# A change to a kernel

A Trainium2 kernel in raw Bass. Each change is traced through the code before it is run; then its result is given, and at the end why.

## The inputs

From the reference program:

~~~python
D_MODEL = 1024
BATCH = 1
SEQ = 256
DEPTH = 2
CTX_LEN = 256
GRID_W = 64
N_HEADS = 8
HEAD_DIM = 64
ATT_W = N_HEADS * HEAD_DIM
WIN_ROWS = 8
WIN_COLS = 16
HY_W = 512
HY_ORDER = 2
HY_SHORT = 3
HY_EMB = 33
HY_BANDS = (HY_EMB - 1) // 2
HY_FILT = 64
HY_DECAY_TARGET = 1e-2
HY_FAST_PCT = 0.3
HY_SLOW_PCT = 1.5
HY_MAX_DECAY = math.log(HY_DECAY_TARGET) / HY_FAST_PCT
HY_MIN_DECAY = math.log(HY_DECAY_TARGET) / HY_SLOW_PCT
HY_DECAY_SHIFT = 0.05
PROJ_W = 3 * ATT_W + 3 * HY_W + 2 * D_MODEL
D_FF = 2816
N_EXPERTS = 8
TOP_K = 2
N_DENSE = (DEPTH + 1) // 2
N_MOE = DEPTH // 2
N_MOD = 6
EPS = 1e-6
kernel_name = "hybrid_na_hyena_moe_dit_block"
_drawn_inputs = setup_inputs
def setup_inputs(seed: int = 0) -> dict:
    key = jax.random.key(seed)
    ks = jax.random.split(key, 32)
    f32 = jnp.float32
    def nrm(k, shape, s):
        return s * jax.random.normal(k, shape, f32)
    D = D_MODEL
    return {
        'x': nrm(ks[0], (BATCH, SEQ, D), 1.0),
        'c': nrm(ks[1], (BATCH, D), 1.0),
        'ctx': nrm(ks[2], (BATCH, CTX_LEN, D), 1.0),
        'c_ctx': nrm(ks[3], (D,), 1.0),
        'w_mod': nrm(ks[4], (DEPTH, D, N_MOD * D), 0.5 * D ** -0.5),
        'b_mod': nrm(ks[5], (DEPTH, N_MOD * D), 0.02),
        'norm1_g': 1.0 + nrm(ks[6], (DEPTH, D), 0.02),
        'norm2_g': 1.0 + nrm(ks[7], (DEPTH, D), 0.02),
        'w_in': nrm(ks[8], (DEPTH, D, PROJ_W), D ** -0.5),
        'rpb': nrm(ks[9], (DEPTH, N_HEADS, 2 * WIN_ROWS - 1, 2 * WIN_COLS - 1), 0.1),
        'hy_conv_w': nrm(ks[10], (DEPTH, HY_SHORT, 3 * HY_W), HY_SHORT ** -0.5),
        'hy_conv_b': nrm(ks[11], (DEPTH, 3 * HY_W), 0.02),
        'hy_w1': nrm(ks[12], (DEPTH, HY_EMB, HY_FILT), HY_EMB ** -0.5),
        'hy_b1': nrm(ks[13], (DEPTH, HY_FILT), 0.1),
        'hy_w2': nrm(ks[14], (DEPTH, HY_FILT, HY_FILT), HY_FILT ** -0.5),
        'hy_b2': nrm(ks[15], (DEPTH, HY_FILT), 0.1),
        'hy_w3': nrm(ks[16], (DEPTH, HY_FILT, HY_ORDER * HY_W), 0.05 * HY_FILT ** -0.5),
        'hy_freq': 1.0 + nrm(ks[17], (DEPTH, 2, HY_FILT), 0.02),
        'hy_bias': nrm(ks[18], (DEPTH, HY_ORDER, HY_W), 0.5),
        'w_pa': nrm(ks[19], (DEPTH, ATT_W, D), ATT_W ** -0.5),
        'w_pb': nrm(ks[20], (DEPTH, HY_W, D), HY_W ** -0.5),
        'w_o': nrm(ks[21], (DEPTH, D, D), D ** -0.5),
        'ffn_w1': nrm(ks[22], (N_DENSE, D, D_FF), D ** -0.5),
        'ffn_w3': nrm(ks[23], (N_DENSE, D, D_FF), D ** -0.5),
        'ffn_w2': nrm(ks[24], (N_DENSE, D_FF, D), D_FF ** -0.5),
        'moe_router': nrm(ks[25], (N_MOE, D, N_EXPERTS), D ** -0.5),
        'moe_w1': nrm(ks[26], (N_MOE, N_EXPERTS, D, D_FF), D ** -0.5),
        'moe_w3': nrm(ks[27], (N_MOE, N_EXPERTS, D, D_FF), D ** -0.5),
        'moe_w2': nrm(ks[28], (N_MOE, N_EXPERTS, D_FF, D), D_FF ** -0.5),
        'final_g': 1.0 + nrm(ks[29], (D,), 0.02),
    }
def setup_inputs(seed=0):
    import zlib
    import numpy as np
    out = dict(_drawn_inputs(seed))
    spreads = {}
    factors = {'norm1_g': 6.966,
     'norm2_g': 15.917,
     'rpb': 48.185,
     'hy_conv_b': 8.0,
     'hy_b1': 3.435,
     'hy_b2': 2.899,
     'hy_freq': 8.0,
     'final_g': 8.87}
    for name, (base, spread) in spreads.items():
        noise = np.random.default_rng([zlib.crc32(name.encode()), seed]).standard_normal(out[name].shape)
        drawn = base * np.exp(spread * noise) if base else spread * noise
        out[name] = __import__('jax').numpy.asarray(drawn.astype(out[name].dtype))
    for name, factor in factors.items():
        out[name] = (out[name] * factor).astype(out[name].dtype)
    return out
~~~

## The kernel

This version passes the check below. Parts that the changes do not touch are left out, as marked.

~~~python
import math
from contextlib import ExitStack
import numpy as np
import concourse.bass as bass
from concourse import mybir
F32 = mybir.dt.float32
R32 = mybir.dt.float32r
U32 = mybir.dt.uint32
ALU = mybir.AluOpType
ACT = mybir.ActivationFunctionType
AX = mybir.AxisListType.X
P = 128
D = 1024
DK = D // P
L = 256
TOK = 2 * L
# ... lines 17 to 25 left out
BLK = 256
# ... lines 27 to 37 left out
SMALL = (("cc", 2 * DK), ("ident", P), ("b_mod", 96), ("norm1_g", 2 * DK), ("norm2_g", 2 * DK),
# ... lines 39 to 42 left out
MOD_U, U_U, QKV_U, MERGE_U, WO_U, UP_U, DOWN_U = 24, 6, 6, 16, 4, 22, 16
MRING = 4
# ... lines 45 to 50 stand in the diff
CAP, GRP = 96, 32
ROUNDS = 3
FF_W = (256, 256, 192)
UNIT_KB = 8
SLOTS_KB = (48, 56, 64, 72, 80, 88, 96, 108, 116, 163, 171, 0, 8, 16)
# ... lines 56 to 80 left out
def build(nc, t, out):
    base, n_units = unit_bases()
    top = ExitStack()
    with top:
        def sem(name):
            return top.enter_context(nc.semaphore(name))
        def sb(stack, name, shape, dt=F32):
            return stack.enter_context(nc.sbuf_tensor(name, shape, dt))
        X = sb(top, "x_residual", [P, DK, TOK])
# ... lines 90 to 95 left out
        ident = part_of("ident")
# ... lines 97 to 104 left out
        ones = sb(top, "ones", [P, P])
        eps = sb(top, "eps", [P, 1])
        unused = sb(top, "unused", [P, 1])
        svec = sb(top, "svec", [P, DK, P // MRING])
# ... lines 109 to 113 left out
        sq = sb(top, "squares", [P, 2, TOK])
        act1 = sb(top, "filter_act", [P, L])
        PS = top.enter_context(nc.psum_tensor("psum", [P, 8, 512], F32))
# ... lines 117 to 121 left out
        mring = sb(m1, "mod_units", [P, MRING, 2048])
# ... lines 123 to 141 left out
        def mod_rows(l, i):
            return mrow if l or 2 <= i < LATE_TRIP else mrow0[:]
# ... lines 144 to 187 left out
        ering = [at(f"expert_units{n}", kb, [P, 2048]) for n, kb in enumerate(SLOTS_KB)]
# ... lines 189 to 223 left out
        evac = sem("evac")
        dve_chain = sem("dve_chain")
# ... lines 226 to 231 stand in the diff
        setup_done = sem("setup_done")
        f_pe, f_po, f_ac, f_dv = (sem("f_" + s) for s in ("pe", "po", "ac", "dv"))
        n_sq, n_pe, n_rt = sem("n_sq"), sem("n_pe"), sem("n_rt")
# ... lines 235 to 257 left out
        z_d, z_yh, z_yl, z_c = (sem("z_" + s) for s in ("down", "yh", "yl", "copy"))
        e_y0, e_y3, e_yh, e_yl = (sem("e_" + s) for s in ("y0", "y3", "yh", "yl"))
# ... lines 260 to 265 stand in the diff
                return mslots_late[n][:]
            if n < MRING - 1:
                return mslots[n][:]
            return mslot1[:] if i == 1 else mslot2[:]
# ... lines 270 to 280 left out
        pooled = [0, 6, 6, 6, 0, 0]
        adds_before = [sum(c - 1 for c in pooled[:q] if c) for q in range(6)]
# ... lines 283 to 292 left out
            return sum(GATHER_STEPS) * g + sum(GATHER_STEPS[:i])
        def gather_out(i, j):
# ... lines 295 to 300 stand in the diff
            return PS[:, bank + r // 2, r % 2 * BLK:r % 2 * BLK + w]
        block = top.enter_context(nc.Block())
        @block.sync
        def _(sp):
            def load(u, s, dst, src):
                sp.dma_start(dst, src).then_inc(raw_in[s], 16)
            def free(u):
                if not isinstance(u, int) or u >= 2:
                    sp.wait_ge(lo_done, u - 1)
# ... lines 310 to 313 left out
            def mod_load(i, n):
                into = m0_in if i else m_in
                sp.dma_start(mslot(0, i, n), unit(t["w_mod"][0], MRING * i + n)).then_inc(into[n], 16)
            for l in range(2):
                b = base[l]
                if l == 0:
                    sp.dma_start(mlp[:], t["mlp"]).then_inc(mlp_in, 16)
                    sp.dma_start(X[:, 0:4, :], t["x_all"][:, 0:4, :]).then_inc(x_in[0], 16)
                    sp.dma_start(X[:, 4:DK, :], t["x_all"][:, 4:DK, :]).then_inc(x_in[1], 16)
                    sp.dma_start(fw3s[0], t["hy_w3"]).then_inc(tap_in[0], 16)
                    sp.dma_start(decays[0][:], t["decay"]).then_inc(tap_in[0], 16)
                    sp.dma_start(dftks[0][:], t["dftk"]).then_inc(tap_in[0], 16)
                    for i in range(2):
                        for n in range(MRING):
# ... lines 328 to 330 left out
                    for u in range(2, U_U):
                        for n in range(MRING if u < LATE_TRIP else 0):
                            sp.wait_ge(md_pe, MRING * (u - 1) + n + 1)
                            if u == 2 and n == MRING - 1:
                                sp.wait_ge(f_dv, 4)
# ... lines 336 to 338 left out
                else:
                    with sp.Fori(0, U_U // 2) as i:
                        for s in range(2):
                            free(b["u"] + 2 * i + s)
                            sp.wait_ge(n_pe, 8 * 2 + pooled[2])
                            load(0, s, raw[:, s, :], unit(t["w_in"][l], 2 * i + (OFF_U // BLK + s)))
                with sp.Fori(0, QKV_U // 2) as i:
# ... lines 346 to 354 left out
                for n in range(WO_U):
                    if n == 2 and l == 0:
                        sp.wait_ge(unit_done, b["wo"])
                        sp.wait_ge(m_sum, 4)
                        for m in range(MRING):
                            mod_load(LATE_TRIP, m)
                    free(b["wo"] + n)
                    load(0, n % 2, raw[:, n % 2, :], unit(t["w_o"][l], n))
                if l == 0:
                    with sp.Fori(0, NB) as i:
# ... lines 365 to 370 left out
                            load(0, s, raw[:, s, 0:11 * P], unit(t["ffn_w2"], 2 * i + s))
                    with sp.Fori(0, DK) as i:
# ... lines 373 to 384 stand in the diff
                        if kind == "down":
                            into, src = ering[n % RING][:], t["moe_w2"][e, 4 * r + u]
                        elif r < 2:
                            into, src = ering[n % RING][:], t["moe_" + kind][e, 4 * r + u]
                        else:
                            into, src = ering[n % RING][:, 0:8 * FF_W[2]], t["moe_" + kind + "_rest"][e, u]
                        sp.dma_start(into, src).then_inc(e_in[n % RING], 16)
            experts(0)
            sp.wait_ge(flag_ready, 1)
            with sp.If(sp.value_load(overi[0:1, 0:1], min_val=0, max_val=1) == 1):
                experts(1)
                experts(2)
            for i in range(4):
                sp.wait_ge(o_ready, 2 * i + 2)
                sp.dma_start(out[2 * i * P:(2 * i + 2) * P].rearrange("(k p) t -> p k t", p=P),
                             X[:, 2 * i:2 * i + 2, L:TOK]).then_inc(out_done, 16)
            sp.wait_ge(out_done, 64)
        @block.gpsimd
        def _(pool):
# ... lines 404 to 409 left out
            def square_add(q, k):
                c0 = norm_c0[q]
                pool.wait_ge(n_sq, 8 * q + k + 1)
                if k == 1 and q > 1:
                    pool.wait_ge(n_pe, 8 * q)
                if k > 1:
                    pool.wait_ge(n_add, adds_before[q] + k - 1)
                one = sq[:, 0, c0:TOK] if k == 1 else square_sum(q)
                nc.gpsimd.tensor_tensor(square_sum(q), one, sq[:, k % 2, c0:TOK], ALU.add).then_inc(n_add, 1)
            def mod1_loads(i):
                for n in range(MRING):
                    pool.wait_ge(md_pe, MOD_U + MRING * i + n - MRING + 1)
                    load(mring[:, n, :], t["w_mod"][1][MRING * i + n], m1_in[n])
            for l in range(2):
                if l == 1:
                    load(decays[1][:], t["decay"], tap_in[1])
# ... lines 426 to 438 stand in the diff
                pool.wait_ge(y_lo, (2 if l == 0 else 3))
                load(mask[:], t["mask"], bias_in)
                load(bias[:], t["rpb"][l], bias_in)
                for k in range(1, pooled[2 * l + 1]):
                    square_add(2 * l + 1, k)
# ... lines 444 to 447 left out
        def _(act):
            A = nc.scalar.activation
            def hi(u, s, half, n=2048):
# ... lines 451 to 453 left out
                A(WH[:, s, 0:n], raw[:, s, 0:n], ACT.Copy).then_inc(hi_done, 1)
            def gate_hi(u, i, j):
# ... lines 456 to 461 left out
                A(to, of, ACT.Copy).then_inc(hi_done if j else half_hi, 1)
            def ahead_loop(b, i, stride, n):
                u0 = b + n + 2
# ... lines 465 to 470 stand in the diff
                    act.wait_ge(n_pe, 8 * q + k - 1)
                slot = k % 2
                A(sq[:, slot, c0:TOK], X[:, k, c0:TOK], ACT.Square).then_inc(n_sq, 1)
            def root_table():
                A(unused[:], eps[:, 0:1], ACT.Sqrt)
            def norm_root(q):
                c0 = norm_c0[q]
                act.wait_ge(n_pe, 8 * q + 8)
                A(rs[:, c0:TOK], PS[:, 0 if q >= 4 else 7, c0:TOK], ACT.Sqrt, bias=eps[:, 0:1], scale=1.0 / D).then_inc(n_rt, 1)
            def norm_hi(q, shift, hh, first=0, count=2 * DK):
# ... lines 481 to 483 left out
                for j in range(first, min(first + count, len(todo))):
# ... lines 485 to 488 left out
                    A(dst, sq[:, it % 2, 0:L], ACT.Identity,
                      bias=mod[:, mb + k, s:s + 1]).then_inc(n_hi, 1)
            def spectrum_out(l, q):
                act.wait_ge(f_pe, 11 * l + 4 + q)
                A(spec[:, q // 5, q % 5, :], PS[:, spectrum_bank(l, q), :], ACT.Copy).then_inc(f_ac, 1)
            def filter_arg(j):
                act.wait_ge(f_pe, j + 1)
                A(arg[:, j, :], PS[:, 6, 0:L], ACT.Identity, bias=mlp[:, FB_AT + 2 * j:FB_AT + 2 * j + 1]).then_inc(f_ac, 1)
            def filter_sine(j):
                act.wait_ge(f_po, j + 1)
                A((act0, act1)[j][:], arg[:, j, :], ACT.Sin).then_inc(f_ac, 1)
            conv_items = 0
            att_n = att_q = 0
            for l in range(2):
                b = base[l]
                c0 = 0 if l == 0 else L
                if l == 0:
# ... lines 506 to 516 left out
                    A(svec[:, :, 0:2], cvec, ACT.Silu).then_inc(s_ready, 1)
# ... lines 518 to 556 left out
                for o in range(2):
                    for s in range(l, 2):
# ... lines 559 to 567 left out
                        if o == 1:
                            act.wait_ge(y_z, n + 1)
                            A(OHH[:, :, s * L:(s + 1) * L], zt[:, :, :], ACT.Copy).then_inc(y_hi, 1)
# ... lines 571 to 576 left out
                A(V[:, 2:4, :], PS[:, 2:4, :], ACT.Copy).then_inc(evac, 1)
# ... lines 578 to 581 left out
                def probs_out(m):
# ... lines 583 to 586 left out
                    A(PTS[n // 2 % 2][:, n % 2, 0:width], PS[:, 6, 0:width], ACT.Copy).then_inc(a_pt, 1)
# ... lines 588 to 591 left out
                for m in range(len(steps) + 4):
# ... lines 593 to 596 left out
                    if r == sig_at and i < 4:
                        act.wait_ge(unit_done, b["merge"] + 2 * i + 1)
                        act.wait_ge(g_part, 4 * l + i)
                        A(sq[:, :, c0:TOK], PS[:, 0:2, c0:TOK], ACT.Tanh, scale=0.5).then_inc(g_sig, 1)
# ... lines 601 to 614 left out
                for i in range(4):
# ... lines 616 to 625 left out
                    A(sg[:, :, c0:TOK], PS[:, bank:bank + 2, c0:TOK], ACT.Tanh, scale=0.5).then_inc(m_sig, 1)
                    merge_hi(8 + 2 * i + 3)
                    act.wait_ge(m_sum, 4 * l + i + 1)
                    A(MH[:, 2 * i:2 * i + 2, c0:TOK], sg[:, :, c0:TOK], ACT.Identity, scale=0.5).then_inc(m_hi, 1)
# ... lines 630 to 638 left out
                if l == 0:
                    norm_hi(1, SHIFT2, HH)
                    act.nop().then_inc(up_silu, 1)
                    with act.Fori(0, NB) as i:
# ... lines 643 to 645 left out
                        A(sq[:, :, :], PS[:, 0:2, :], ACT.Silu).then_inc(up_silu, 1)
                        ahead_loop(b["up"], i, 2, 1)
                        act.wait_ge(up_mid, i + 2)
                        A(MDH[:, bass.ds(2 * i, 2), :], sq[:, :, :], ACT.Copy).then_inc(up_hi, 1)
# ... lines 650 to 660 left out
            def tokens_hi(hf):
                for c in range(2):
                    act.wait_ge(h_tr, 2 * hf + c + 1)
                    A(HTH[:, c, hf * 512:(hf + 1) * 512], PS[:, HTB[2 * hf + c], :], ACT.Copy).then_inc(h_ev, 1)
# ... lines 665 to 667 left out
            A(gt[:, :, 1:2], gt[:, :, 0:1], ACT.Exp).then_inc(r_ev, 1)
            def experts(g):
                def gathered(i):
                    for j in range(0, GATHER_STEPS[i], 2):
                        act.wait_ge(g_pe, gather_steps_before(g, i) + j + 1)
                        A(*gather_out(i, j), ACT.Copy).then_inc(g_act, 1)
                def silu(e, r):
# ... lines 675 to 678 left out
                    A(sil[:, :, 0:FF_W[r]], up_out(0, FF_W[r]), ACT.Silu).then_inc(e_silu, 1)
                def turned(e, r):
# ... lines 681 to 688 left out
                    A(midT[:, 3, :].rearrange("p (r j) -> p r j", r=ROUNDS), of[:, :, CAP:P], ACT.Copy).then_inc(e_t0, 1)
                def product_out(e):
# ... lines 691 to 695 left out
                    A(YO[0:CAP, 0:3 * BLK].rearrange("p (r f) -> p r f", r=3), up_out(4, BLK)[0:CAP], ACT.Copy).then_inc(e_y0, 1)
                def weighted(e):
# ... lines 698 to 702 left out
                    A(YH[0:CAP, :], YO[0:CAP, :], ACT.Identity, scale=wslot[0:CAP, e:e + 1]).then_inc(e_yh, 1)
                def last_weighted():
# ... lines 705 to 708 left out
                    A(YH[0:CAP, 0:2 * BLK], PS[0:CAP, 4, :], ACT.Identity, scale=w).then_inc(z_yh, 1)
                    act.wait_ge(e_use, done_at(g, e, "down", 2))
                    A(YH[0:CAP, 2 * BLK:3 * BLK], PS[0:CAP, 5, 0:BLK], ACT.Identity, scale=w).then_inc(z_yh, 1)
                    act.wait_ge(z_c, g + 1)
                    A(YH[0:CAP, 3 * BLK:D], YO[0:CAP, 3 * BLK:D], ACT.Identity, scale=w).then_inc(z_yh, 1)
                def scatter_turned():
                    for q in range(4):
                        act.wait_ge(p_tr, 4 * g + q + 1)
                        A(selT[0:CAP, 2 * q:2 * q + 2, :], PS[0:CAP, 6 + q % 2, :].rearrange("p (e t) -> p e t", e=2), ACT.Copy).then_inc(p_selT, 1)
                    act.wait_ge(p_wpe, g + 1)
                    A(wslot[0:CAP, :], PS[0:CAP, 7, 0:NE], ACT.Copy).then_inc(p_w, 1)
# ... lines 720 to 734 left out
                turned(NE - 1, 2)
# ... lines 736 to 750 left out
        def _(dve):
            V_ = nc.vector
            TT, TS, STT = V_.tensor_tensor, V_.tensor_scalar, V_.scalar_tensor_tensor
# ... lines 754 to 767 left out
            def gate_lo(u, i, j):
# ... lines 769 to 772 left out
                low, of, high = (w.rearrange("p (k j f) -> p k j f", j=2, f=P)[:, :, j, :]
                                 for w in (WL[:, 0, :], raw[:, 0, :], WH[:, 0, :].bitcast(F32)))
# ... lines 775 to 785 stand in the diff
            def mod_both(l, i):
                mod_row(l, i)
                mod_out(l, i)
            def norm_reciprocal(q):
                c0 = norm_c0[q]
                dve.wait_ge(n_rt, q + 1)
                link(V_.reciprocal(rs[:, c0:TOK], rs[:, c0:TOK]))
            def norm_lo(q, shift, scale, hh, hl):
# ... lines 794 to 797 left out
                def low(j):
# ... lines 799 to 802 left out
                    STT(hl[:, k, dst], sq[:, it % 2, 0:L], mod[:, mb + k, s:s + 1],
                        hh[:, k, dst].bitcast(F32), ALU.add, ALU.subtract).then_inc(n_lo, 1)
                for j, (k, s) in enumerate(todo):
# ... lines 806 to 808 left out
                    STT(sq[:, it % 2, 0:L], X[:, k, s * L:(s + 1) * L], scale[:, k, s:s + 1],
# ... lines 810 to 814 left out
            V_.memset(ones[:], 1.0).then_inc(setup_done, 1)
            V_.memset(svec[:], 0.0).then_inc(setup_done, 1)
            V_.memset(eps[:], EPS).then_inc(setup_done, 1)
# ... lines 818 to 821 left out
            for l in range(2):
# ... lines 823 to 836 left out
                if l == 0:
# ... lines 838 to 845 left out
                    dve.wait_ge(md_out, 2)
# ... lines 847 to 873 left out
                if l == 0:
                    dve.wait_ge(md_out, LATE_TRIP)
# ... lines 876 to 922 left out
                def v_out(half):
                    dve.wait_ge(unit_done, b["qkv"] + QKV_U)
                    dve.wait_ge(y_lo, conv_c)
                    V_.tensor_copy(V[:, 2 * half:2 * half + 2, :], PS[:, 2 * half:2 * half + 2, :]).then_inc(evac, 1)
# ... lines 927 to 941 left out
                for m in range(len(steps) + 4):
# ... lines 943 to 974 left out
                    if r == 0 and 1 <= i <= 4:
                        dve.wait_ge(g_sig, 4 * l + i)
                        dve.wait_ge(unit_done, b["merge"] + 2 * i)
                        STT(part[:, 2 * i - 2:2 * i, c0:TOK], sq[:, :, c0:TOK], 1.0, PS[:, 2:4, c0:TOK], ALU.add, ALU.mult).then_inc(g_part, 1)
# ... lines 979 to 1000 left out
                for n in range(WO_U):
                    dve.wait_ge(unit_done, b["wo"] + n + 1)
                    for j in range(2):
                        for s in range(l, 2):
                            m = 2 * n + j
                            cols = slice(s * L, (s + 1) * L)
                            last = STT(X[:, m, cols], PS[:, 2 * (n % 2) + j, cols], mod[:, MCH * l + GATE1 * DK + m, s:s + 1],
                                       X[:, m, cols], ALU.mult, ALU.add)
# ... lines 1009 to 1012 left out
                if l == 0:
# ... lines 1014 to 1016 left out
                    mod_both(0, LATE_TRIP)
                    with dve.Fori(0, NB) as i:
# ... lines 1019 to 1022 left out
                        TT(sq[:, :, :], sq[:, :, :], PS[:, 2:4, :], ALU.mult).then_inc(up_mid, 1)
                        dve.wait_ge(up_hi, i + 1)
                        TT(MDL[:, bass.ds(2 * i, 2), :], sq[:, :, :], MDH[:, bass.ds(2 * i, 2), :].bitcast(F32),
# ... lines 1026 to 1035 stand in the diff
                        dve.wait_ge(unit_done, b["down"] + 2 * m + 2)
                        for s in range(2):
                            cols = slice(s * L, (s + 1) * L)
                            last = STT(X[:, m, cols], PS[:, m % 2, cols], mod[:, GATE2 * DK + m, s:s + 1],
# ... lines 1040 to 1048 stand in the diff
                    TT(HTL[:, c, hf * 512:(hf + 1) * 512], PS[:, HTB[2 * hf + c], :],
                       HTH[:, c, hf * 512:(hf + 1) * 512].bitcast(F32), ALU.subtract).then_inc(h_lo, 1)
# ... lines 1051 to 1054 left out
            link(V_.tensor_copy(logits[:], PS[:, 4:6, 0:NE]))
            for c in range(2):
                last = V_.max(tv[:, c, :], logits[:, c, :])
            link(last)
            for c in range(2):
                last = V_.max_index(ti[:, c, :], tv[:, c, :], logits[:, c, :])
            link(last)
            link(V_.tensor_copy(tif[:], ti[:]))
# ... lines 1063 to 1065 left out
            TT(msk[:], oh[:, :, 0, :], oh[:, :, 1, :], ALU.add).then_inc(r_mask, 1)
            TT(gt[:, :, 0:1], tv[:, :, 1:2], tv[:, :, 0:1], ALU.subtract).then_inc(r_top, 1)
            dve.wait_ge(r_mask, 1)
            link(TS(rank[:], msk[:], -1000.0, 1000.0, ALU.mult, ALU.add))
            tokens_lo(0)
            dve.wait_ge(r_rank, 1)
            link(TT(rank[:], rank[:], PS[:, 5, 0:2 * NE].rearrange("p (c e) -> p c e", c=2), ALU.add))
            def gate_weights():
                dve.wait_ge(r_ev, 1)
                link(TS(gt[:, :, 2:3], gt[:, :, 1:2], 1.0, None, ALU.add))
                link(V_.reciprocal(gt[:, :, 2:3], gt[:, :, 2:3]))
# ... lines 1077 to 1079 left out
            def overflow():
                dve.wait_ge(r_cnt, 1)
                link(V_.tensor_reduce(over[:, 0:1], PS[:, 4, 0:NE], AX, ALU.max))
                TS(overi[:, 0:1], over[:, 0:1], CAP + 0.5, None, ALU.is_gt).then_inc(flag_ready, 1)
                dve.wait_ge(flag_ready, 1)
            def experts(g):
                def gathered(i):
                    for j in range(1, GATHER_STEPS[i], 2):
                        dve.wait_ge(g_pe, gather_steps_before(g, i) + j + 1)
                        V_.tensor_copy(*gather_out(i, j)).then_inc(g_dve, 1)
# ... lines 1090 to 1097 left out
                def turned(e, r):
# ... lines 1099 to 1102 left out
                    elif e:
                        dve.wait_ge(e_use, done_at(g, e - 1, "down", 2))
                    if r == 2:
                        V_.tensor_copy(midT[:, 4:6, :], PS[:, 7, 0:2 * CAP].rearrange("p (t j) -> p t j", t=2)).then_inc(e_t1, 1)
                    else:
                        of = PS[:, 7, 0:ROUNDS * P].rearrange("p (r j) -> p r j", r=ROUNDS)
                        V_.tensor_copy(midT[:, 4:7, :], of[:, :, 0:CAP])
                        V_.tensor_copy(midT[:, 7, :].rearrange("p (r j) -> p r j", r=ROUNDS), of[:, :, CAP:P]).then_inc(e_t1, 1)
                def weighted(e):
# ... lines 1112 to 1114 left out
                    elif g:
                        dve.wait_ge(z_yl, 4 * g)
                    for r in range(ROUNDS):
                        last = V_.tensor_copy(YO[GRP * r:GRP * (r + 1), 3 * BLK:D], part_out(4, r, BLK)[CAP:P, :])
# ... lines 1119 to 1121 left out
                def scattered(e, rs_):
                    for r in rs_:
                        dve.wait_ge(sc_pe, 4 * (NE * g + e) + r + 1)
                        for j in range(2):
                            f = 2 * r + j
                            ins = STT(X[:, f, L:TOK], PS[:, scatter_bank(e, r), j * L:(j + 1) * L], mod[:, MCH + GATE2 * DK + f, 1:2],
                                      X[:, f, L:TOK], ALU.mult, ALU.add)
                        ins.then_inc(sc_ev, 1)
                def last_weighted():
# ... lines 1131 to 1134 left out
                    def fourth(r):
                        return V_.tensor_copy(YO[GRP * r:GRP * (r + 1), 3 * BLK:D], part_out(4, r, BLK)[CAP:P, :])
# ... lines 1137 to 1153 left out
                for i in range(NE // 2):
# ... lines 1155 to 1157 left out
                    if i == 0:
                        if g == 0:
# ... lines 1160 to 1165 stand in the diff
                    if e:
                        turned(e - 1, 2)
# ... lines 1168 to 1170 left out
                    turned(e, 0)
# ... lines 1172 to 1175 left out
                    turned(e, 1)
# ... lines 1177 to 1179 left out
                turned(NE - 1, 2)
# ... lines 1181 to 1187 left out
            link(V_.reciprocal(rs[:, L:TOK], rs[:, L:TOK]))
            for k in range(DK):
                STT(X[:, k, L:TOK], X[:, k, L:TOK], gf[:, k:k + 1], rs[:, L:TOK], ALU.mult, ALU.mult).then_inc(o_ready, 1)
        @block.tensor
        def _(pe):
            MM, TR = nc.tensor.matmul, nc.tensor.transpose
            def mm3(o, wh, wl, xh, xl, first, last):
                MM(o, wh, xh, start=first, stop=False)
                MM(o, wh, xl, start=False, stop=False)
                return MM(o, wl, xh, start=False, stop=last)
# ... lines 1198 to 1209 left out
            def norm_sums(q, ks=range(DK)):
                c0 = norm_c0[q]
                for k in ks:
                    if k < pooled[q] - 1:
                        continue
                    if k == pooled[q] - 1:
                        pe.wait_ge(n_add, adds_before[q] + pooled[q] - 1)
# ... lines 1217 to 1236 stand in the diff
            def mod_turn(l, i):
                pe.wait_ge(md_row, MTRIPS * l + i + 1)
# ... lines 1239 to 1245 stand in the diff
                for k in range(DK):
                    pe.wait_ge(n_lo, items_before[q] + per * (k + 1))
# ... lines 1248 to 1251 left out
            def hyena_inputs(l):
                for n in range(U_U):
# ... lines 1254 to 1260 left out
                    if l == 0 and 1 <= n < LATE_TRIP - 1:
                        mod_turn(0, 1 + n)
                    if l == 0 and n < LATE_TRIP - 2:
                        mod_units(0, 2 + n)
            def filter_taps(l):
                pe.wait_ge(tap_in[l], 16 * 3)
                r = slice(64 * l, 64 * l + 64)
                for o in range(2):
                    for pc in range(2):
                        last = MM(PS[:, 2 * l + 2 * o + pc, :], act1[r, pc * P:(pc + 1) * P], fw3s[l][r, o, :],
                                  start=True, stop=True)
                last.then_inc(f_pe, 1)
            def filter_spectra(l, first=0, end=10):
                for q in range(first, end):
# ... lines 1275 to 1289 left out
                    for c in range(2):
                        if g == 3:
                            for h in range(2):
                                last = MM(PS[h * HALF:(h + 1) * HALF, bank, :], dftks[l][:, c, 6 * HALF:7 * HALF], tapss[l][:, o, c, :],
                                          start=c == 0, stop=c == 1)
                        else:
                            f = 7 * HALF if g == 4 else g * BINS
                            last = MM(PS[:, bank, :], dftks[l][:, c, f:f + BINS], tapss[l][:, o, c, :],
# ... lines 1298 to 1301 left out
            for l in range(2):
                last = MM(PS[64 * l:64 * l + 64, 6, 0:L], mlp[0:33, FW1_AT + 64 * l:FW1_AT + 64 * l + 64], pos, start=True, stop=True)
# ... lines 1304 to 1307 left out
            for l in range(2):
                r = slice(64 * l, 64 * l + 64)
                last = MM(PS[r, 6, 0:L], mlp[r, FW2_AT:FW2_AT + 64], act0[r, :], start=True, stop=True)
# ... lines 1311 to 1317 left out
            mod_units(0, 0)
            filter_spectra(0, 2, 3)
            mod_turn(0, 0)
            filter_spectra(0, 3, 6)
            mod_units(0, 1)
            filter_spectra(0, 6, 7)
            mod_turn(0, 1)
            filter_spectra(0, 7)
            conv_items = 0
            att_n = att_q = 0
# ... lines 1328 to 1340 stand in the diff
                        ready(b["qkv"] + n)
                        pe.wait_ge(evac, evb[l]["qkv"] + n - 1)
# ... lines 1343 to 1348 left out
                for o in range(2):
                    for s in range(l, 2):
# ... lines 1351 to 1356 left out
                        for c in range(2):
                            for ch in range(4):
                                last = TR(PS[:, 4 + c, ch * P:(ch + 1) * P], UV[:, ch, s * L + c * P:s * L + (c + 1) * P], ident)
# ... lines 1360 to 1364 left out
                        for j in range(2):
                            for g in range(2):
                                f = slice((2 * j + g) * BINS, (2 * j + g + 1) * BINS)
                                for c in range(2):
                                    last = MM(PS[0:BINS, 6 - 2 * j + g, :], dftf[:, c, f], VT[:, c, :], start=c == 0, stop=c == 1)
# ... lines 1370 to 1372 left out
                        for ch in range(4):
                            for g in range(3):
                                last = MM(PS[:, 6 + ch // 2, (ch % 2) * L:(ch % 2 + 1) * L], Y[:, g, ch * P:(ch + 1) * P], dfti[:, g, :],
# ... lines 1376 to 1426 left out
                def sums_turn(turned):
                    pe.wait_ge(a_rb, att_q + 1)
                    pe.wait_ge(a_pt, att_n + turned)
# ... lines 1430 to 1532 left out
                if l == 0:
                    mod_units(0, LATE_TRIP)
# ... lines 1535 to 1542 left out
                    mod_turn(0, LATE_TRIP)
# ... lines 1544 to 1549 left out
                    for m in range(DK):
                        pe.wait_ge(evac, evb[l]["down"] + m - 1)
                        for s in range(2):
# ... lines 1553 to 1558 left out
                                last = mm3(PS[:, m % 2, :], WH[:, s, w], WL[:, s, w], MDH[:, k, :], MDL[:, k, :],
                                           k == 0, k == FK - 1)
# ... lines 1561 to 1573 stand in the diff
                for c in range(2):
                    last = MM(PS[:, 4 + c, 0:NE], mo_h[:, k, c * P:(c + 1) * P], router[:, k, :], start=k == 0, stop=k == DK - 1)
                if k == DK - 1:
                    last.then_inc(r_pe, 1)
                for c in range(2):
# ... lines 1579 to 1584 stand in the diff
            MM(PS[:, 4, 0:NE], ones[:], msk[:, 0, :], start=True, stop=False)
            MM(PS[:, 4, 0:NE], ones[:], msk[:, 1, :], start=False, stop=True).then_inc(r_cnt, 1)
            pe.wait_ge(h_ev, 2)
            pe.wait_ge(h_lo, 2)
            def experts(g):
                def gather(i):
                    first, n = GATHERS[i][0], len(GATHERS[i])
                    kp, before = DK // GATHER_STEPS[i], gather_steps_before(g, i)
                    for j in range(GATHER_STEPS[i]):
# ... lines 1594 to 1598 left out
                        elif i:
                            pe.wait_ge((e_t0, e_t1)[j % 2], ROUNDS * (NE * g + first - 1) + 2)
                        for kk in range(kp):
                            k = kp * j + kk
                            for h, src in enumerate((HTH, HTL)):
                                for c in range(2):
                                    ins = MM(PS[:, 6 + j % 2, kk * n * CAP:(kk + 1) * n * CAP], src[:, c, k * P:(k + 1) * P],
# ... lines 1606 to 1609 left out
                def up(e, kind, r):
# ... lines 1611 to 1618 left out
                    for u in range(4):
                        arrived(n + u)
                        W = ering[(n + u) % RING][:, 0:8 * w].rearrange("p (k c f) -> p k c f", k=2, c=4)
# ... lines 1622 to 1673 left out
                def last_down():
                    e, E = NE - 1, NE * g + NE - 1
                    n = unit_at(g, e, "down", 2)
                    for rr in range(ROUNDS):
                        o = part_out(4, rr, BLK)
                        for u in range(3):
# ... lines 1680 to 1684 left out
                            for kk in range(2):
                                k = 2 * u + kk
                                for q in range(4):
                                    s, c = (q, rr) if q < 3 else (rr, 3)
                                    ins = MM(o[GRP * q:GRP * (q + 1), :], midT[:, k, GRP * s:GRP * (s + 1)], W[:, kk, c, :],
# ... lines 1690 to 1694 left out
                def scatter(e, rs_):
# ... lines 1696 to 1698 left out
                    for r in rs_:
# ... lines 1700 to 1703 left out
                        elif e < NE - 1:
                            pe.wait_ge(sc_ev, 4 * E + r - 1)
                        for j in range(2):
                            f = 2 * r + j
                            o = PS[:, scatter_bank(e, r), j * L:(j + 1) * L]
                            MM(o, YH[0:CAP, f * P:(f + 1) * P], selT[0:CAP, e, :], start=True, stop=False)
                            ins = MM(o, YL[0:CAP, f * P:(f + 1) * P], selT[0:CAP, e, :], start=False, stop=True)
                        ins.then_inc(sc_pe, 1)
                def scatter_turn():
                    for q in range(4):
# ... lines 1714 to 1718 left out
                        for j in range(2):
                            for c in range(2):
                                ins = TR(PS[0:CAP, 6 + q % 2, j * L + c * P:j * L + (c + 1) * P], sel[:, c, 2 * q + j, :].bitcast(F32), ident)
                        ins.then_inc(p_tr, 1)
                    pe.wait_ge(p_selT, 4 * g + 4)
                    for e in range(NE):
                        for c in range(2):
                            ins = MM(PS[0:CAP, 7, e:e + 1], sel[:, c, e, :].bitcast(F32), wex[:, c, e:e + 1], start=c == 0, stop=c == 1)
                    ins.then_inc(p_wpe, 1)
# ... lines 1728 to 1733 stand in the diff
                    if e:
                        turn(e - 1, 2)
                    up(e, "up3", 0)
# ... lines 1737 to 1767 left out
        self.eng, self.sem, self.n, self.i, self.per = eng, sem, 0, None, 0
# ... lines 1769 to 1879 left out
~~~

## The check

Each version is built for the chip and then run in the instruction-level simulator with its race detector on. The run must end, and the outputs must be finite and agree with the reference within bounds. A version can fail by a data race, a semaphore race, a deadlock, NaN or inf, wrong values, a read of memory that it has not written, or a refusal by the build. The simulator fills memory that was never written with NaN and refuses most reads of bytes that still belong to an earlier tile. The race detector takes semaphore waits and drains, with what follows from them, as order. Queue order serves between TensorE's matmuls and transposes, except in the row-tile case below; on another engine it does not order a compute instruction's write after an earlier compute instruction's read, whatever the distance. It also counts as data races, when nothing orders them, two engines on one PSUM bank and 32-partition quadrant, reads included; two matmuls from different row tiles of one tiling mode into one bank and quadrant; and two Pool instructions in which different Q7 cores both read or both write the same 16 partitions, the cores being counted from each operand's start partition. A wait on an engine's compute instruction covers its earlier compute instructions. Most reads of SBUF or PSUM bytes last written under another tensor's name are refused, padding included.

## Change 1, to the kernel above

~~~diff
--- before.py
+++ after.py
@@ -45,6 +45,7 @@
 MCH = 48
 MTRIPS = MOD_U // MRING
 MODB, MTB = 4, 5
+LATE_MOD_SLOT = 7
 LATE_TRIP = MTRIPS - 1
 QK_AT = [{0: (0,), 1: (1,), 2: (2,), 3: (3,)}, {0: (0, 1), 1: (2, 3)}]
 SHIFT1, SCALE1, GATE1, SHIFT2, SCALE2, GATE2 = range(6)
@@ -226,6 +227,7 @@
         s_ready = sem("s_ready")
         m_in = [sem(f"m_in{n_}") for n_ in range(MRING)]
         m1_in = [sem(f"m1_in{n_}") for n_ in range(MRING)]
+        m2_in = [sem(f"m2_in{n_}") for n_ in range(MRING)]
         m0_in = [sem(f"m0_in{n_}") for n_ in range(MRING)]
         md_pe = sem("md_pe")
         md_row, md_tr, md_out = sem("md_row"), sem("md_turn"), sem("md_out")
@@ -260,6 +262,8 @@
         g_pe, g_act, g_dve, sc_pe, sc_ev = (sem("g_" + s) for s in ("pe", "act", "dve", "scpe", "scev"))
         p_wpe, p_w = sem("p_weight_pe"), sem("p_weight")
         def mslot(l, i, n):
+            if (l, i) == (1, MTRIPS - 1):
+                return ering[LATE_MOD_SLOT + n][:]
             if l or i == 0:
                 return mring[:, n, :]
             if i == LATE_TRIP:
@@ -295,6 +299,12 @@
             n, kp = len(GATHERS[i]), DK // GATHER_STEPS[i]
             return G[:, kp * j:kp * (j + 1), 0:n, :], \
                 PS[:, 6 + j % 2, 0:kp * n * CAP].rearrange("p (k e s) -> p k e s", k=kp, e=n)
+        def last_square(k):
+            return sq[:, k % 2, k // 2 % 2 * L:(k // 2 % 2 + 1) * L]
+        def mod_rows_out(l, i):
+            return PS[:, 6 if (l, i) == (1, MTRIPS - 1) else MODB, 0:BLK]
+        def mod_turn_out(l, i):
+            return PS[:, 6, BLK:2 * BLK] if (l, i) == (1, MTRIPS - 1) else PS[:, MTB, 0:BLK]
         def up_out(bank, w):
             return PS[:, bank:bank + 2, :].rearrange("p b (r f) -> p (b r) f", f=BLK)[:, 0:ROUNDS, 0:w]
         def part_out(bank, r, w):
@@ -373,12 +383,16 @@
                         down_loads(i)
             sp.wait_ge(unit_done, base[1]["wo"])
             sp.wait_ge(m_lo, 8)
+            for n in range(MRING):
+                sp.dma_start(mslot(1, MTRIPS - 1, n), t["w_mod"][1][MOD_U - MRING + n]).then_inc(m2_in[n], 16)
             def experts(g):
                 for e, kind, r in SEQ:
                     for u in range(units_of(kind, r)):
                         n = unit_at(g, e, kind, r) + u
                         if n >= RING:
                             sp.wait_ge(e_use, n - RING + 1)
+                        elif n == LATE_MOD_SLOT:
+                            sp.wait_ge(md_pe, 2 * MOD_U)
                         elif n == EARLY_SLOTS:
                             sp.wait_ge(lo_done, n_units)
                             sp.wait_ge(unit_done, n_units)
@@ -426,13 +440,14 @@
                     load(dftks[1][:], t["dftk"], tap_in[1])
                     pool.wait_ge(unit_done, base[0]["down"])
                     mod1_loads(0)
-                    for k in range(1, MTRIPS):
+                    for k in range(1, MTRIPS - 1):
                         mod1_loads(k)
                         if k > 1:
                             square_add(2, k - 1)
-                    pool.wait_ge(md_pe, 2 * MOD_U)
+                    pool.wait_ge(md_pe, 2 * MOD_U - MRING)
                     load(fw3s[1], t["hy_w3"], tap_in[1])
-                    square_add(2, MTRIPS - 1)
+                    for k in range(MTRIPS - 2, pooled[2]):
+                        square_add(2, k)
                 pool.wait_ge(unit_done, base[l]["u"] + 1 - l)
                 dft_loads()
                 pool.wait_ge(y_z, (4 if l == 0 else 6))
@@ -465,6 +480,11 @@
                 hi(u0 + stride * i, n % 2, u0 // 2 + (stride // 2) * i)
             def norm_square(q, k):
                 c0 = norm_c0[q]
+                if q >= 4:
+                    if k >= 4:
+                        act.wait_ge(n_pe, 8 * q + k - 3)
+                    A(last_square(k), X[:, k, L:TOK], ACT.Square).then_inc(n_sq, 1)
+                    return
                 if 2 <= k < pooled[q] + 2:
                     act.wait_ge(n_add, adds_before[q] + max(1, k - 2))
                 elif 8 * q + k >= 2:
@@ -775,11 +795,11 @@
                 TT(low, of, high, ALU.subtract).then_inc(lo_done if j else half_lo, 1)
             def mod_row(l, i):
                 dve.wait_ge(md_pe, MOD_U * l + MRING * i + MRING)
-                V_.tensor_copy(mod_rows(l, i), PS[:, MODB, 0:BLK]).then_inc(md_row, 1)
+                V_.tensor_copy(mod_rows(l, i), mod_rows_out(l, i)).then_inc(md_row, 1)
             def mod_out(l, i):
                 dve.wait_ge(md_tr, MTRIPS * l + i + 1)
                 m = bass.ds(MCH * l + 2 * MRING * i, 2 * MRING)
-                turned = PS[:, MTB, 0:BLK].rearrange("p (j n x) -> p n j x", j=2, n=MRING)[:, :, :, 0:2]
+                turned = mod_turn_out(l, i).rearrange("p (j n x) -> p n j x", j=2, n=MRING)[:, :, :, 0:2]
                 TT(mod[:, m, :].rearrange("p (n j) s -> p n j s", j=2), turned,
                    bmod[:, m].rearrange("p (n j) -> p n j", j=2).unsqueeze(3).to_broadcast([P, MRING, 2, 2]),
                    ALU.add).then_inc(md_out, 1)
@@ -1026,10 +1046,10 @@
                            ALU.subtract).then_inc(up_lo, 1)
                     dve.wait_ge(md_out, MTRIPS)
                     for m in range(DK):
-                        if 1 <= m <= MTRIPS:
+                        if 1 <= m < MTRIPS:
                             mod_row(1, m - 1)
                         lo(b["down"] + 2 * m + 2, 0, 11 * P if m < DK - 1 else 2048)
-                        if 1 <= m <= MTRIPS:
+                        if 1 <= m < MTRIPS:
                             mod_out(1, m - 1)
                         if m == DK - 1:
                             decayed(1)
@@ -1040,9 +1060,10 @@
                                        X[:, m, cols], ALU.mult, ALU.add)
                         last.then_inc(evac, 1)
                         lo(b["down"] + 2 * m + 3, 1, 11 * P if m < DK - 1 else 2048)
-                    dve.wait_ge(md_out, 2 * MTRIPS)
+                    dve.wait_ge(md_out, 2 * MTRIPS - 1)
                 else:
                     norm_lo(3, SHIFT2, na2, None, None)
+                    mod_row(1, MTRIPS - 1)
             def tokens_lo(hf):
                 for c in range(2):
                     dve.wait_ge(h_ev, 2 * hf + c + 1)
@@ -1160,6 +1181,7 @@
                             tokens_lo(1)
                         gathered(0)
                         if g == 0:
+                            mod_out(1, MTRIPS - 1)
                             gate_weights()
                             overflow()
                 for e in range(NE):
@@ -1217,20 +1239,22 @@
                         MM(PS[:, 7, c0:TOK], ones[:], square_sum(q), start=True, stop=False).then_inc(n_pe, pooled[q])
                         continue
                     pe.wait_ge(n_sq, 8 * q + k + 1)
-                    MM(PS[:, 0 if q >= 4 else 7, c0:TOK], ones[:], sq[:, k % 2, c0:TOK], start=k == 0, stop=k == DK - 1).then_inc(n_pe, 1)
+                    MM(PS[:, 0 if q >= 4 else 7, c0:TOK], ones[:], last_square(k) if q >= 4 else sq[:, k % 2, c0:TOK], start=k == 0, stop=k == DK - 1).then_inc(n_pe, 1)
             def mod_units(l, i):
                 if l or i:
                     pe.wait_ge(md_row, MTRIPS * l + i)
                 rows = P // MRING
                 for k in range(DK):
                     for n in range(MRING):
-                        if k == 0 and l:
+                        if k == 0 and (l, i) == (1, MTRIPS - 1):
+                            pe.wait_ge(m2_in[n], 16)
+                        elif k == 0 and l:
                             pe.wait_ge(m1_in[n], 16 * (i + 1))
                         elif k == 0 and i:
                             pe.wait_ge(m0_in[n], 16 * i)
                         elif k == 0:
                             pe.wait_ge(m_in[n], 16)
-                        last = MM(PS[n * rows:(n + 1) * rows, MODB, 0:BLK], svec[:, k, :],
+                        last = MM(mod_rows_out(l, i)[n * rows:(n + 1) * rows], svec[:, k, :],
                                   mslot(l, i, n)[:, k * BLK:(k + 1) * BLK], start=k == 0, stop=k == DK - 1)
                         if k == DK - 1:
                             last.then_inc(md_pe, 1)
@@ -1239,7 +1263,7 @@
                 if l or i:
                     pe.wait_ge(md_out, MTRIPS * l + i)
                 for j in range(2):
-                    last = TR(PS[:, MTB, j * P:(j + 1) * P], mod_rows(l, i)[:, j * P:(j + 1) * P], ident)
+                    last = TR(mod_turn_out(l, i)[:, j * P:(j + 1) * P], mod_rows(l, i)[:, j * P:(j + 1) * P], ident)
                 last.then_inc(md_tr, 1)
             def streamed(q, c0):
                 per = (items_before[q + 1] - items_before[q]) // DK
@@ -1328,13 +1352,13 @@
             for l in range(2):
                 b = base[l]
                 c0 = 0 if l == 0 else L
-                pe.wait_ge(md_out, MTRIPS * 2 if l else 2)
+                pe.wait_ge(md_out, MTRIPS * 2 - 1 if l else 2)
                 if l:
                     filter_spectra(l)
                 pe.wait_ge(f_ac, 10 * l + 14)
                 hyena_inputs(l)
                 pe.wait_ge(dft_in, 16 * 2 * (l + 1))
-                pe.wait_ge(md_out, MTRIPS * 2 if l else LATE_TRIP)
+                pe.wait_ge(md_out, MTRIPS * 2 - 1 if l else LATE_TRIP)
                 def qk_half(n, j):
                     first = c0 if n < 2 else 0
                     if j == 0:
@@ -1561,13 +1585,14 @@
                             last.then_inc(unit_done, 1)
                             if s == 0 and m:
                                 norm_sums(2, [m - 1])
-                            if s == 0 and 1 <= m <= MTRIPS:
+                            if s == 0 and 1 <= m < MTRIPS:
                                 mod_turn(1, m - 1)
-                        if m < MTRIPS:
+                        if m < MTRIPS - 1:
                             mod_units(1, m)
                         if m == DK - 2:
-                            pe.wait_ge(md_out, 2 * MTRIPS)
+                            pe.wait_ge(md_out, 2 * MTRIPS - 1)
                             filter_taps(1)
+            mod_units(1, MTRIPS - 1)
             pe.wait_ge(n_rt, 4)
             for k in range(DK):
                 pe.wait_ge(n_hi, items_before[3] + k + 1)
@@ -1579,6 +1604,7 @@
                     turned = TR(PS[:, HTB[2 * (k // 4) + c], k % 4 * P:(k % 4 + 1) * P], mo_h[:, k, c * P:(c + 1) * P], ident)
                     if k % 4 == 3:
                         turned.then_inc(h_tr, 1)
+            mod_turn(1, MTRIPS - 1)
             pe.wait_ge(r_mask, 1)
             MM(PS[:, 5, 0:2 * NE], tri[:], msk[:].rearrange("p c e -> p (c e)"), start=True, stop=True)
             MM(PS[:, 5, NE:2 * NE], ones[:], msk[:, 0, :], start=False, stop=True, skip_group_check=True).then_inc(r_rank, 1)
@@ -1728,6 +1754,8 @@
                 if g:
                     pe.wait_ge(sc_ev, 4 * NE * g)
                 pe.wait_ge(p_sel, NE // 2 * g + 1)
+                if g == 0:
+                    pe.wait_ge(md_out, 2 * MTRIPS)
                 gather(0)
                 for e in range(NE):
                     up(e, "up1", 0)
~~~

### Trace

1. The hunks in order.
- Constant `LATE_MOD_SLOT = 7`.
- Semaphores `m2_in[0..3]`.
- `mslot(1, 5, n)` becomes `ering[7 + n]`.
- Helpers `last_square` (four 256-column quarters of `sq`), `mod_rows_out` (bank 6, columns 0:256 for the last trip) and `mod_turn_out` (bank 6, columns 256:512).
- Sync queue: four loads into slots 7..10 ahead of `experts`, and a wait on `md_pe` at n == 7.
- Pool: trips 0..4 only, with `square_add` re-split.
- ACT: `norm_square` for q >= 4.
- DVE: `mod_row`/`mod_out` read through the helpers. The down loop handles five trips. `mod_row(1, 5)` follows `norm_lo(3)`. `mod_out(1, 5)` follows `gathered(0)`.
- PE: `norm_sums` operand, `mod_units` waits and bank, and `mod_turn` target. Waits on `md_out` become 11. The down loop has five trips, then `mod_units(1, 5)`, then `mod_turn(1, 5)` after the token transposes, and `pe.wait_ge(md_out, 2 * MTRIPS)` before `gather(0)`.

2. Which modulation chunks move? MOD_U = 24 and MRING = 4 give MTRIPS = 6. Trip 5 writes `bass.ds(48 + 40, 8)`, which is chunks 40..47 of layer 1. GATE2 = 5 gives 5 * DK = 40, so exactly the layer-1 GATE2 moves. Its printed reader is `scattered`, through `mod[:, MCH + GATE2 * DK + f, 1:2]`, which runs in the expert phase. SHIFT2 and SCALE2 (24..39) come from trips 3 and 4 and stay in the down loop. The delay itself is therefore meaningful.

3. Do the Pool pieces keep their counts? `pooled[2]` = 6, so adds k = 1..5 are needed. The loop k = 1..4 performs adds 1, 2 and 3, and `range(4, 6)` performs 4 and 5. `m1_in[n]` gets five increments of 16, and PE waits `16 * (i + 1)` for i = 0..4, at most 80. The wait before the `fw3s[1]` load becomes md_pe >= 44, reached by trip 4 (24 + 20). Counts agree.

4. The trip-5 weights. Four loads go to `ering[7..10]`, at 108, 116, 163 and 171 KB, each 8 KB, each with its own `m2_in[n]`. PE waits `m2_in[n]` >= 16 on k == 0. Trip 5 is source unit MOD_U - MRING + n = 20 + n, which is right. The loads wait on `unit_done` at wo and on m_lo 8. What else lives at 163 and 171 KB, and the value of `EARLY_SLOTS`, stand in left-out lines, so no claim rests there. The expert load into slot 7 waits md_pe >= 48, posted by the last matmul of `mod_units(1, 5)`. Slots 8..10 come later on the same Sync queue, after that wait. The overwrite is closed by `sp.wait_ge(md_pe, 2 * MOD_U)`.

5. The final squares. `last_square(k)` for k = 0, 1, 2, 3 is (slot 0, low), (1, low), (0, high), (1, high), and k = 4 returns to the first. The wait for k = 4 is n_pe >= 8q + 1, which is matmul 0 done. For k = 7 it is 8q + 4, which is matmul 3 done. PE uses the same function, so reads match writes. The [P, 256] shape matches `c0 = L` if `norm_c0` is L there, and `norm_c0[4]` is in a left-out line.

6. PE's first visit to bank 6. `mod_units(1, 5)` waits md_row >= 6 + 5 = 11, posted by `mod_row(1, 4)` in the down loop at m = 5. It writes four 32-partition quadrants of bank 6, columns 0:256, at column tiles n * 32 with full K, so there is one row tile. `mod_row(1, 5)` waits md_pe >= 24 + 20 + 4 = 48. That makes md_row 12. `mod_turn(1, 5)` waits md_row >= 12, so PE does not write bank 6 while DVE reads the rows. Its second wait is md_out >= 6 + 5 = 11, also posted. It writes columns 256:512 and posts md_tr to 12. The HTB banks and the last earlier reader of bank 6 are in left-out lines.

7. How many `md_out` increments exist by then? Layer 0 gives 6, since the DVE code waits `md_out, MTRIPS` at the down loop. In the down loop `if 1 <= m < MTRIPS: mod_out(1, m - 1)` runs for m = 1..5 and gives trips 0..4, five more. The sum is 11, agreeing with the new `2 * MTRIPS - 1` waits. The twelfth comes only from the added `mod_out(1, MTRIPS - 1)`.

8. Is the twelfth increment reachable before PE needs it? PE, at the head of `experts(0)`:
`pe.wait_ge(p_sel, NE // 2 * g + 1)`
`if g == 0: pe.wait_ge(md_out, 2 * MTRIPS)`
`gather(0)`
So no matmul of `gather(0)` is issued until md_out reaches 12. On DVE, in `experts(0)` at i == 0, the order is `tokens_lo(1)`, `gathered(0)`, then `mod_out(1, MTRIPS - 1)`. `gathered(0)` is
`for j in range(1, GATHER_STEPS[i], 2): dve.wait_ge(g_pe, gather_steps_before(g, i) + j + 1)`.
With g = 0 and i = 0 the base is 0, so for j = 1 it waits g_pe >= 2.

9. Could that loop be empty? It is empty only if GATHER_STEPS[0] is 1. The constant is in a left-out line, but the printed shape bounds it: `PS[:, 6 + j % 2, 0:kp * n * CAP]` must fit one bank of 512 fp32. With one step kp = 8, and 8 * 1 * 96 = 768 > 512 even for n = 1. So there are at least two steps, and the j = 1 wait exists.

10. Could g_pe reach 2 from elsewhere? Its numbering, `sum(GATHER_STEPS) * g + sum(GATHER_STEPS[:i])`, starts at 0 for the first gather, and ACT waits on the same count. The increment line in `gather` is left out, but the waits tie counts 1 and 2 to its steps 0 and 1. PE issues those only after the new wait.

11. Could DVE run `mod_out` ahead? The Trainium skill's PSUM page calls VectorE's queue strict FIFO, and the wait stands in DVE's own program before `mod_out`. The cycle closes: PE waits md_out 12, which needs DVE past `gathered(0)`, which needs g_pe 2, which needs PE in `gather(0)`. ACT waits on g_pe 1, and Sync later stalls on `flag_ready`, which `overflow()` posts after the same point. No branch or schedule avoids it.

12. Weighing. The pool counts, the slot-7 handover, the squares and the row copy close on printed lines. Earlier occupancy of slots 9 and 10 and of bank 6 is unseen, and only possible as a fault. The crossed order of `mod_out(1, 5)` behind `gathered(0)`, against the PE wait before `gather(0)`, is certain on every run. The forecast is that the run stops at the first gather of expert group 0 with PE and DVE waiting on each other.

Verdict before the run: it deadlocks (chance of passing: 3 in 100).

### Result

The version deadlocked.

~~~text
DeadlockException: Deadlock detected!
simulate(): machine quiescent with 54 timeline(s) still parked — deadlock:
  core 0 I-11493: parked on SemWait { wait: SyncWait { sync_type: semaphore, id: 135, ant_name: Some("md_out"), wait_mode: sem_ge_imm, wait_value: Some(12), wait_reg: None }, receive_overhead_ns: 29 }
  core 0 I-3107: 
~~~

## Trying a fix

Steps 8 and 11 found this: I-11493, parked on `md_out` for 12, matches PE's wait before `gather(0)`. The message is cut at I-3107. Only `mod_out(1, MTRIPS - 1)` supplies the twelfth count, so it has to stand before `gathered(0)` on DVE.

~~~diff
--- before.py
+++ after.py
@@ -1180,7 +1180,7 @@
                         if g == 0:
                             tokens_lo(1)
+                            mod_out(1, MTRIPS - 1)
                         gathered(0)
                         if g == 0:
-                            mod_out(1, MTRIPS - 1)
                             gate_weights()
                             overflow()
~~~

`mod_out` needs `md_tr` 12, which PE posts before the rank matmuls and without any gather, so DVE can post `md_out` 12 and release `gather(0)`. The wait still keeps the gather out of bank 6 until DVE has read it. No count changes. The remaining risk is a hidden fault in left-out lines: the HTB banks, where `mrow` lies, or slots 9 and 10. Passing is the likelier outcome. Chance of passing: 85 in 100.

The patched version passed the check.

The run confirms that issuing `mod_out(1, MTRIPS - 1)` ahead of `gathered(0)` breaks the cycle; the patched version was not run on a chip. The patch cures the fault: both waits stay, no wait is added, and the late trip stays in the expert phase. DVE now evacuates its gather steps only behind this addition. A point on DVE behind `tokens_lo(0)` would satisfy the same printed waits.

## Why change 1 failed

Each queue runs its own instructions in order, and a wait never ends if it can be satisfied only by an instruction standing behind it, directly or through waits on other queues. Before the change, every `mod_out` of layer 1 ran inside the down loop, so no gather stood in front of any.

A chip would hang as well, though that was not run: the semaphores alone form the cycle, and the Trainium skill's hang guide lists unsatisfiable semaphore waits as a cause of hangs.

The trace in hindsight. Steps 8 to 10 and the cycle of PE and DVE in step 11 decided it, and they hold. Step 11 is false on one side point: Sync does not get as far as `flag_ready`. It stops earlier, inside its `experts(0)`, at `sp.wait_ge(e_use, n - RING + 1)`, because PE uses the expert units only after `gather(0)`. The verdict does not rest on that point. The counts recompute: 6 + 5 = 11, and 8 * 1 * 96 = 768 > 512, so the first gather has at least two steps.

Step 10 inferred the start of `g_pe` from the waits, because the increment line is left out. Step 5 rested on the unseen `norm_c0[4]`.

The open doubts about the earlier use of slots 9 and 10, `EARLY_SLOTS` and the last reader of bank 6 are settled only for the checker, by the patched version, which keeps those lines and passed. The trace named no second fault, and the run showed none.

To carry over. When work is postponed into a later phase and a wait on its last increment is added on one engine, list what the incrementing engine must pass first, and check that none of those waits needs an instruction standing behind the new wait.
